# A change to a kernel

A Trainium2 kernel in raw Bass. Each change is traced through the code before it is run; then its result is given, and at the end why.

## The inputs

From the reference program:

~~~python
D_MODEL = 2048
BATCH = 1
SEQ = 256
DEPTH = 1
DEC_BATCH = 1
DEC_SEQ = 1024
PAST_LEN = 512
GRID_W = 64
NA_HEADS = 16
HEAD_DIM = 64
NA_WIDTH = NA_HEADS * HEAD_DIM
POOL_WINDOWS = (2, 4, 8, 16)
N_POOL = len(POOL_WINDOWS)
POOL_WIDTH = D_MODEL // 2
POOL_GROUP = POOL_WIDTH // N_POOL
MIX_WIDTH = NA_WIDTH + POOL_WIDTH
IN_WIDTH = 3 * NA_WIDTH + POOL_WIDTH
NA_MAX_ROWS = 8
NA_COLS = 16
Q_BLOCK_ROWS_MAX = 8
Q_BLOCK_COLS = 16
CTX_Q_BLOCK = 128
N_EXPERTS = 16
EC_CAPACITY_FACTOR = 2
D_EXPERT = 1024
N_MOD = 6
RMS_EPS = 1e-6
NEG_INF = -1e30
kernel_name = "hybrid_na_pool_ec_diffusion_step"
_drawn_inputs = setup_inputs
def setup_inputs(seed: int = 0) -> dict:
    key = jax.random.key(seed)
    ks = jax.random.split(key, 20)
    nrm = lambda k, shape, s: jax.random.normal(k, shape, jnp.float32) * s
    return {
        'x_prompt': nrm(ks[0], (BATCH, SEQ, D_MODEL), 1.0),
        'x_sample': nrm(ks[1], (DEC_BATCH, DEC_SEQ, D_MODEL), 1.0),
        'cache_k': nrm(ks[2], (DEC_BATCH, DEPTH, PAST_LEN, NA_HEADS, HEAD_DIM), 1.0),
        'cache_v': nrm(ks[3], (DEC_BATCH, DEPTH, PAST_LEN, NA_HEADS, HEAD_DIM), 1.0),
        'c': nrm(ks[4], (DEC_BATCH, D_MODEL), 1.0),
        'c_ctx': nrm(ks[5], (D_MODEL,), 1.0),
        'w_mod': nrm(ks[6], (DEPTH, D_MODEL, N_MOD * D_MODEL), D_MODEL ** -0.5),
        'b_mod': nrm(ks[7], (DEPTH, N_MOD * D_MODEL), 0.02),
        'norm_mix': 1.0 + nrm(ks[8], (DEPTH, D_MODEL), 0.02),
        'norm_ffn': 1.0 + nrm(ks[9], (DEPTH, D_MODEL), 0.02),
        'w_in': nrm(ks[10], (DEPTH, D_MODEL, IN_WIDTH), D_MODEL ** -0.5),
        'rpb': nrm(ks[11], (DEPTH, NA_HEADS, 2 * NA_MAX_ROWS - 1, 2 * NA_COLS - 1), 0.1),
        'w_pool': nrm(ks[12], (DEPTH, N_POOL, POOL_GROUP, POOL_GROUP), POOL_GROUP ** -0.5),
        'pool_scale': 1.0 + nrm(ks[13], (DEPTH, POOL_WIDTH), 0.1),
        'w_out': nrm(ks[14], (DEPTH, MIX_WIDTH, D_MODEL), MIX_WIDTH ** -0.5),
        'w_router': nrm(ks[15], (DEPTH, D_MODEL, N_EXPERTS), D_MODEL ** -0.5),
        'w_gate': nrm(ks[16], (DEPTH, N_EXPERTS, D_MODEL, D_EXPERT), D_MODEL ** -0.5),
        'w_up': nrm(ks[17], (DEPTH, N_EXPERTS, D_MODEL, D_EXPERT), D_MODEL ** -0.5),
        'w_down': nrm(ks[18], (DEPTH, N_EXPERTS, D_EXPERT, D_MODEL), D_EXPERT ** -0.5),
        'norm_final': 1.0 + nrm(ks[19], (D_MODEL,), 0.02),
    }
def setup_inputs(seed=0):
    import zlib
    import numpy as np
    out = dict(_drawn_inputs(seed))
    spreads = {}
    factors = {'norm_mix': 2.837,
     'rpb': 8.0,
     'norm_final': 8.427,
     'cache_k': 8.0,
     'cache_v': 8.0,
     'norm_ffn': 4.887}
    for name, (base, spread) in spreads.items():
        noise = np.random.default_rng([zlib.crc32(name.encode()), seed]).standard_normal(out[name].shape)
        drawn = base * np.exp(spread * noise) if base else spread * noise
        out[name] = __import__('jax').numpy.asarray(drawn.astype(out[name].dtype))
    for name, factor in factors.items():
        out[name] = (out[name] * factor).astype(out[name].dtype)
    return out
~~~

## The kernel

This version passes the check below. Parts that the changes do not touch are left out, as marked.

~~~python
from contextlib import ExitStack
import numpy as np
import concourse.bass as bass
from concourse import mybir
ACT = mybir.ActivationFunctionType
ALU = mybir.AluOpType
AX = mybir.AxisListType
F32 = mybir.dt.float32
F32R = mybir.dt.float32r
U32 = mybir.dt.uint32
ds = bass.ds
P = 128
D = 2048
KD = D // P
LAT, CTX = 1024, 256
TOK = LAT + CTX
PAST = 512
H, DH = 16, 64
# ... lines 19 to 27 left out
E = 16
FE = 1024
KF = FE // P
CAP_L, CAP_C = 2 * LAT // E, 2 * CTX // E
CAP = CAP_L + CAP_C
EPS = 1e-6
# ... lines 34 to 36 left out
TPG = GT // P
CH = 4096
CW = CH // KD
# ... lines 40 to 46 left out
def block_diffusion_step(nc, xcat, condT, bmodT, normmT, normfT, nfin, poolsT, w_mod, w_in, wpool,
                         w_out, wrT, w_gate, w_up, w_down, kcT, vcache, biasE, masks, invcnt, identity,
                         y_prompt, y_sample, new_k, new_v):
    projT = nc.dram_tensor("projT", [IN_W, TOK], F32, kind="Internal").ap()
    mixhi_d = nc.dram_tensor("mixhi", [MIX_W, TOK], F32, kind="Internal").ap()
    mixlo_d = nc.dram_tensor("mixlo", [MIX_W, TOK], F32, kind="Internal").ap()
    mean_d = nc.dram_tensor("window_mean_less_u", [2 * (D - NA_W), TOK], F32, kind="Internal").ap()
    wp_d = nc.dram_tensor("w_pool_by_block", [D - NA_W, 2, P], F32, kind="Internal").ap()
    y_d = nc.dram_tensor("y_resid", [TOK, D], F32, kind="Internal").ap()
    xn_d = nc.dram_tensor("x_ffn_normed", [TOK, D], F32, kind="Internal").ap()
    with ExitStack() as top:
        def sem(name):
            return top.enter_context(nc.semaphore(name))
        def sb(name, shape, dt=F32):
            return top.enter_context(nc.sbuf_tensor(name, shape, dt))
        ps = top.enter_context(nc.psum_tensor("ps", [P, 8, 512], F32))
        ident = sb("ident", [P, P])
        modT = sb("modT", [P, 96, 2])
# ... lines 65 to 70 left out
        addT = sb("addT", [P, 2, KD])
        with nc.sbuf_tensor("xT", [P, KD, TOK], F32, side="right") as xT:
            mod_first(nc, sem, locals(), xT)
            input_projection(nc, sem, locals(), xT)
        attention(nc, sem, locals())
        output_projection(nc, sem, locals())
        with ExitStack() as route:
            top_route = route
            idxL = route.enter_context(nc.sbuf_tensor("idxL", [P, E + 1], U32))
# ... lines 80 to 85 stand in the diff
def w_chunk(w, col, width=CW):
    return w[:, ds(col, width)].rearrange("(k p) n -> p k n", p=P)
def mod_first(nc, sem, v, xT):
    ps, ident, modT, bmod, cT, nmT, mulT, addT, ones = (
        v[n] for n in ("ps", "ident", "modT", "bmod", "cT", "nmT", "mulT", "addT", "ones"))
    xcat = v["xcat"]
    NT = TOK // P
    NG = 4
    SL = 2 * D // CW // NG
    MB = CW // P
# ... lines 96 to 100 left out
    consts_in = sem("m_consts_in")
# ... lines 102 to 115 left out
    with ExitStack() as ctx:
        def sb(name, shape, dt=F32):
            return ctx.enter_context(nc.sbuf_tensor(name, shape, dt))
        raw = sb("m_raw", [P, SL, KD, CW])
# ... lines 120 to 122 left out
        junk = sb("m_junk", [P, D])
        stat = sb("m_stat", [P, 2, 2])
# ... lines 125 to 146 left out
        def _(act):
            def square(t):
                act.wait_ge(x_in[t % XS], 16 * (t // XS + 1))
                if t >= 2:
                    act.wait_ge(x_scaled, t - 1)
                nc.scalar.activation(junk[:], xt[:, t % XS, :], ACT.Square, accum_out=stat[:, t % 2, 0:1]
                                     ).then_inc(x_square, 1)
                act.wait_ge(x_rms, 3 * t + 1)
                nc.scalar.activation(stat[:, t % 2, 1:2], stat[:, t % 2, 0:1], ACT.Sqrt).then_inc(x_rms, 1)
# ... lines 156 to 218 left out
        def _(dve):
            nc.vector.memset(ones[:], 1.0)
            dve.wait_ge(cond_ready, 1)
            def scale_tile(t):
                st = stat[:, t % 2, :]
                dve.wait_ge(x_square, t + 1)
                nc.vector.tensor_scalar(st[:, 0:1], st[:, 0:1], 1.0 / D, EPS, ALU.mult, ALU.add).then_inc(x_rms, 1)
                dve.wait_ge(x_rms, 3 * t + 2)
                nc.vector.reciprocal(st[:, 0:1], st[:, 1:2]).then_inc(x_rms, 1)
                dve.wait_ge(x_rms, 3 * t + 3)
                nc.vector.tensor_scalar(xt[:, t % XS, :], xt[:, t % XS, :], st[:, 0:1], None, ALU.mult
                                        ).then_inc(x_scaled, 1)
# ... lines 231 to 256 left out
def input_projection(nc, sem, v, xT):
    ps, modT, bmod, cT, mulT, addT = (v[n] for n in ("ps", "modT", "bmod", "cT", "mulT", "addT"))
    projT, w_in, w_mod, ones = v["projT"], v["w_in"], v["w_mod"], v["ones"]
    NCH = IN_W // CW
    NQ = 4
    KQ = KD // NQ
    RING = 2
    MB0 = 2 * KD
    THIRDS = ((0, 512), (512, 512), (1024, 256))
# ... lines 266 to 269 left out
    w_loaded = [sem(f"p_w_loaded{s}") for s in range(RING)]
    w_hi_made = sem("p_w_hi_made")
    w_lo_made = sem("p_w_lo_made")
    piece_used = sem("p_piece_used")
# ... lines 274 to 280 left out
    with ExitStack() as ctx:
        def sb(name, shape, dt=F32):
            return ctx.enter_context(nc.sbuf_tensor(name, shape, dt))
# ... lines 284 to 286 left out
        raw = sb("p_raw", [P, RING, KQ, CW])
# ... lines 288 to 456 left out
def attention(nc, sem, v):
    ps, ident, projT, mean_d, wp_d = (v[n] for n in ("ps", "ident", "projT", "mean_d", "wp_d"))
# ... lines 459 to 462 left out
    CB = CTX // P
# ... lines 464 to 507 left out
    THIRDS = ((0, 512), (512, 512), (1024, 256))
# ... lines 509 to 520 left out
    with ExitStack() as ctx:
        def sb(name, shape, dt=F32):
            return ctx.enter_context(nc.sbuf_tensor(name, shape, dt))
# ... lines 524 to 536 left out
        V = sb("V", [P, 4, 4, P])
# ... lines 538 to 544 left out
        st = sb("a_st", [P, 4, 8])
        inv = sb("inv", [P, TOK])
# ... lines 547 to 549 left out
        mean = sb("a_mean", [P, 2, TOK])
# ... lines 551 to 558 left out
        def rows(section, j, first=0, n=TOK):
# ... lines 560 to 921 left out
        def _(pe):
# ... lines 923 to 991 left out
            def batch(j, n, pool=False):
# ... lines 993 to 995 left out
                if n < 4:
                    pe.wait_ge(v_laid, j * 4 + (n + 1))
                    tiles = [vL[:, n, rg * P:rg * P + P] for rg in range(4)]
                else:
                    pe.wait_ge(kx_in, j * 16 + 16)
                    tiles = [kx[:, b * P:b * P + P] for b in range(CB)]
# ... lines 1002 to 1027 left out
def output_projection(nc, sem, v):
    ps, ident, modT = v["ps"], v["ident"], v["modT"]
    xcat, w_out, y_d, mixhi_d, mixlo_d = (v[n] for n in ("xcat", "w_out", "y_d", "mixhi_d", "mixlo_d"))
    NCH = D // CW
    NP = 4
    SLOTS = 2 * NP
    gate_turned = sem("o_gate_turned")
    gate_read = sem("o_gate_read")
    mix_in = [sem(f"o_mix_in{q}") for q in range(4)]
    w_loaded = [sem(f"o_w_loaded{s}") for s in range(2)]
    w_hi_made = sem("o_w_hi_made")
    w_lo_made = sem("o_w_lo_made")
    piece_used = sem("o_piece_used")
# ... lines 1041 to 1045 left out
    with nc.sbuf_tensor("gate_row", [P, 2, D], F32) as gate_row:
        with ExitStack() as ctx:
            def sb(name, shape, dt=F32):
                return ctx.enter_context(nc.sbuf_tensor(name, shape, dt))
            mhi = sb("mhi", [P, KD, GT], F32R)
            mlo = sb("mlo", [P, KD, GT], F32R)
            raw = sb("o_raw", [P, 2, CH])
# ... lines 1053 to 1055 left out
            tmp = sb("o_tmp", [P, 2, CW])
# ... lines 1057 to 1065 left out
            def _(sp):
                def load_w(g, n, s):
                    sp.wait_ge(w_lo_made, g * (NCH * NP) + n * NP + NP)
                    sp.dma_start(slot(raw, s), w_chunk(w_out, n * CW)).then_inc(w_loaded[s], 16)
# ... lines 1070 to 1116 left out
            def _(dve):
# ... lines 1118 to 1132 left out
                def add_tile(g, n, t, s):
                    at = g * (NCH * TPG) + n * TPG + t
# ... lines 1135 to 1161 left out
            def _(pe):
                for c in range(2):
                    for b in range(4):
# ... lines 1165 to 1167 left out
                        for k in range(4):
                            col = modT[:, 32 + 4 * b + k, c:c + 1].broadcast_to([P, P])
# ... lines 1170 to 1181 left out
                def piece_there(g, i, s, q):
                    pe.wait_ge(w_lo_made, g * (NCH * NP) + i * (2 * NP) + (s * NP + q + 1 + SLOTS))
                def by_rows(g, i, s):
                    for k in range(KD):
# ... lines 1186 to 1194 left out
                        if k % 4 == 3 and k < KD - 1:
                            last.then_inc(piece_used, 1)
                def by_tiles(g, i, s):
                    for t in range(TPG):
                        free_bank(g, i, s, t)
                        for k in range(KD):
# ... lines 1201 to 1203 left out
                            if t == TPG - 1 and k % 4 == 3 and k < KD - 1:
                                last.then_inc(piece_used, 1)
                        last.then_inc(tile_done, 1)
                with pe.Fori(0, 2) as g:
                    by_rows(g, 0, 0)
                    by_tiles(g, 0, 1)
                    with pe.Fori(1, NCH // 2) as i:
                        for s in range(2):
# ... lines 1212 to 1414 stand in the diff
    NUP = 2 * FE // CW
    DW = CH // KF
    ND = D // DW
    NCH = NUP + ND
    NP = 4
    EP = NCH * NP
    SLOTS = 2 * NP
    NGR = 6
# ... lines 1423 to 1437 stand in the diff
    sum_read = sem("e_sum_read")
    sum_copied = sem("e_sum_copied")
    silu_made = sem("e_silu_made")
    h_made = sem("e_h_made")
    h_hi = sem("e_h_hi")
    h_lo = sem("e_h_lo")
    ys_made = sem("e_ys_made")
    affinity_set = sem("e_affinity_set")
    scattered = sem("e_scattered")
    ctx_low_copied = sem("e_ctx_low_copied")
    ctx_summed = sem("e_ctx_summed")
# ... lines 1449 to 1456 stand in the diff
        xg_c = sb("e_xg_c", [CAP_C, D])
        xs = sb("e_xs", [P, KD, 2 * CAP], F32R)
        tmp = sb("e_tmp", [P, XB, 3, CAP])
        gsum = sb("e_gsum", [P, 2, CAP])
        usum = sb("e_usum", [P, 2, CAP])
        gact = sb("e_gact", [P, 2, CAP])
        hf = sb("e_hf", [P, 2, CAP])
        h = sb("e_h", [P, KF, 2 * CAP], F32R)
        ys_l = sb("e_ys_l", [P, D])
        ys_c = sb("e_ys_c", [CAP_C, D])
        ctx_low = sb("e_ctx_low", [CAP_C, 2, DW])
        ctx_sum = sb("e_ctx_sum", [CAP_C, 2, DW])
        index_l = sb("e_index_l", [P, 1], U32)
        index_c = sb("e_index_c", [CAP_C, 1], U32)
        carried = sb("e_carried", [P, 1])
        aff_l = sb("e_aff_l", [P, 1])
        aff_c = sb("e_aff_c", [CAP_C, 1])
        block = ctx.enter_context(nc.Block())
        def piece(t, c, q):
            if c % NCH < NUP:
                b, half = divmod(q, 2)
                return t[:, c % 2, :].rearrange("p (k n) -> p k n", k=KD)[:, half * 8:half * 8 + 8, b * P:b * P + P]
            return t[:, c % 2, q * 1024:q * 1024 + 1024].rearrange("p (k n) -> p k n", k=8)
        @block.sync
# ... lines 1481 to 1496 stand in the diff
                nc.gpsimd.tensor_copy(index_l[:], idxL[:, ds(e, 1)]).then_inc(index_set, 1)
                nc.gpsimd.tensor_copy(index_c[:], idxC[0:CAP_C, ds(e, 1)]).then_inc(index_set, 1)
            def carry_waits():
                nc.gpsimd.tensor_tensor(carried[:], ident[:, 0:1], ident[:, 0:1], ALU.add)
            def gather():
                nc.gpsimd.indirect_dma_start(xg_l[:], None, xn_d, bass.IndirectOffsetOnAxis(index_l[:, 0:1], 0)
                                             ).then_inc(gathered, 16)
                nc.gpsimd.indirect_dma_start(xg_c[:], None, xn_d, bass.IndirectOffsetOnAxis(index_c[:, 0:1], 0)
                                             ).then_inc(gathered, 16)
            def add_to_y(e, indices_set):
# ... lines 1507 to 1510 left out
                for rows, index in ((ys_l, index_l), (ys_c, index_c)):
                    nc.gpsimd.indirect_dma_start(y_d, bass.IndirectOffsetOnAxis(index[:, 0:1], 0), rows[:], None,
                                                 compute_op=ALU.add).then_inc(scattered, 16)
# ... lines 1514 to 1530 left out
        def _(act):
# ... lines 1532 to 1568 left out
            def expert(e, last=False):
                for c in range(NCH):
# ... lines 1571 to 1588 left out
                    if c in (NUP + 1, NUP + 2) and not last:
                        modulate_xs(e + 1, TURNS[c - NUP - 1])
                        xs_high(e + 1, TURNS[c - NUP - 1])
                copy_ctx_low(e, ND - 1)
            make_hi(0, 0, range(NP))
            for groups in TURNS:
                modulate_xs(0, groups)
                xs_high(0, groups)
            with act.Fori(0, E - 1) as e:
                expert(e)
            expert(E - 1, True)
        @block.vector
# ... lines 1601 to 1610 stand in the diff
                    nc.vector.tensor_tensor(piece(wlo, c, q), piece(raw, c, q), piece(whi, c, q).bitcast(F32),
                                            ALU.subtract).then_inc(w_lo_made, 1)
            def build_xs(n, groups):
                for r in groups:
                    k0, k1 = GROUPS[r]
                    dve.wait_ge(xs_hi, n * NGR + r + 1)
                    nc.vector.tensor_tensor(xs[:, k0:k1, CAP:2 * CAP], tmp[:, r % XB, 0:k1 - k0, :],
                                            xs[:, k0:k1, 0:CAP].bitcast(F32), ALU.subtract).then_inc(xs_made, 1)
            def add_halves(e, j, what, b):
                bank = 2 * what + b
                dve.wait_ge(piece_used, e * EP + (2 * j + what) * NP + 2 * b + 2 + SLOTS)
                if what and j:
                    dve.wait_ge(h_made, e * KF + 2 * (j - 1) + b + 1 + AHEAD)
                elif what:
                    dve.wait_ge(h_made, e * KF + AHEAD)
                out = (gsum, usum)[what][:, b, :]
                nc.vector.tensor_copy(out, ps[:, bank, CAP:2 * CAP]).then_inc(sum_copied, 1)
                dve.wait_ge(sum_copied, e * (2 * NUP) + 4 * j + bank + 1)
                nc.vector.tensor_tensor(out, out, ps[:, bank, 0:CAP], ALU.add).then_inc(sum_read, 1)
            def multiply(e, j, b):
                dve.wait_ge(silu_made, e * KF + 2 * j + b + 1)
                dve.wait_ge(sum_read, e * (2 * NUP) + 4 * j + 2 + b + 1 + AHEAD)
                nc.vector.tensor_tensor(hf[:, b, :], gact[:, b, :], usum[:, b, :], ALU.mult).then_inc(h_made, 1)
            def h_low(e, j, b):
                dve.wait_ge(h_hi, e * KF + 2 * j + b + 1)
# ... lines 1636 to 1638 left out
                nc.vector.tensor_tensor(h[:, 2 * j + b, CAP + CAP_C:2 * CAP], full[:, 0:CAP_L], hi[:, 0:CAP_L],
                                        ALU.subtract).then_inc(h_lo, 1)
            def scale_ys(e, d):
                dve.wait_ge(piece_used, e * EP + (NUP + d) * NP + NP + SLOTS)
                cols = slice(d * DW, d * DW + DW)
                bank = 4 + (d % 2) * 2
# ... lines 1645 to 1654 left out
            def expert(e, last=False):
                for c in range(NCH):
# ... lines 1657 to 1668 left out
                    elif c == NUP:
                        h_low(e, KF // 2 - 1, 1)
                        dve.wait_ge(scattered, e * 32 + FIRST)
                        nc.vector.tensor_copy(aff_l[:], gL[:, ds(e, 1)]).then_inc(affinity_set, 1)
                        nc.vector.tensor_copy(aff_c[:], gC[0:CAP_C, ds(e, 1)]).then_inc(affinity_set, 1)
# ... lines 1674 to 1685 left out
                    elif c in (NUP + 1, NUP + 2) and not last:
                        build_xs(e + 1, TURNS[c - NUP - 1])
                scale_ys(e, ND - 1)
            make_lo(0, 0, range(NP))
            build_xs(0, range(NGR))
            with dve.Fori(0, E - 1) as e:
                expert(e)
# ... lines 1693 to 1706 stand in the diff
                    k0, k1 = GROUPS[r]
                    if r >= XB:
                        pe.wait_ge(xs_modulated, n * NGR + (r - XB + 1))
                    elif banks_free is not None and r == 0:
                        pe.wait_ge(sum_read, banks_free + AHEAD)
                    for k in range(k0, k1):
                        at = (k - k0) * CAP
                        nc.tensor.transpose(ps[:, r % XB, at:at + CAP_L], xg_l[:, k * P:k * P + P], ident[:])
                    for k in range(k0, k1):
                        at = (k - k0) * CAP
                        last = nc.tensor.transpose(ps[:, r % XB, at + CAP_L:at + CAP], xg_c[:, k * P:k * P + P],
                                                   ident[0:CAP_C, 0:CAP_C])
                    last.then_inc(xs_turned, 1)
            def expert(e, last_expert=False):
                for c in range(NCH):
                    s = c % 2
                    done = e * EP + c * NP + SLOTS
                    if c < NUP:
                        j = c // 2
                        if c == 0:
                            pe.wait_ge(xs_made, e * NGR + NGR)
                            pe.wait_ge(sum_read, e * (2 * NUP) + AHEAD)
                        for b in range(2):
                            bank = ps[:, 2 * s + b, :]
                            if j:
                                pe.wait_ge(sum_read, e * (2 * NUP) + 4 * (j - 1) + 2 * s + b + 1 + AHEAD)
                            for k in range(KD):
                                if k % 8 == 0:
                                    pe.wait_ge(w_lo_made, done + 2 * b + k // 8 + 1)
                                at = k * CW + b * P
# ... lines 1737 to 1741 left out
                                if k % 8 == 7:
                                    last.then_inc(piece_used, 1)
                    else:
# ... lines 1745 to 1747 left out
                        for k in range(KF):
                            if d == 0:
                                pe.wait_ge(h_lo, e * KF + k + 1)
                            if k % 2 == 0:
                                pe.wait_ge(w_lo_made, done + k // 2 + 1)
                            wh, wl = (w[:, s, k * DW:k * DW + DW] for w in (whi, wlo))
                            hh, hl = h[:, k, 0:CAP_L], h[:, k, CAP + CAP_C:2 * CAP]
                            for i, (x, w) in enumerate(((hh, wh), (hh, wl), (hl, wh))):
                                nc.tensor.matmul(bl, x, w, start=(k == 0 and i == 0), stop=(k == KF - 1 and i == 2))
                            parts = [(h[:, k, CAP_L:CAP + CAP_C], wh, 2 * CAP_C), (h[:, k, CAP_L:CAP], wl, CAP_C)]
                            for x, w, rows in parts if k < KF - 1 else parts[::-1]:
                                last = nc.tensor.matmul(bc[0:rows, :], x, w, start=(k == 0 and w is wh),
                                                        stop=(k == KF - 1 and w is wh))
                            if k % 2 == 1:
                                last.then_inc(piece_used, 1)
# ... lines 1763 to 1769 stand in the diff
def final_norm(nc, sem, v):
    y_d, nfin = v["y_d"], v["nfin"]
    NT = TOK // P
    SL = 3
    gain_in = sem("f_gain_in")
    y_in = [sem(f"f_y_in{s}") for s in range(SL)]
    y_square = sem("f_y_square")
    y_rms = sem("f_y_rms")
    y_made = sem("f_y_made")
    stored = [sem(f"f_stored{s}") for s in range(SL)]
    with ExitStack() as ctx:
        def sb(name, shape, dt=F32):
            return ctx.enter_context(nc.sbuf_tensor(name, shape, dt))
        gain = sb("f_gain", [P, D])
        yt = sb("f_yt", [P, SL, D])
        out = sb("f_out", [P, SL, D])
        junk = sb("f_junk", [P, 2, D])
        stat = sb("f_stat", [P, 2, 2])
        block = ctx.enter_context(nc.Block())
        @block.sync
        def _(sp):
            for t in range(NT):
                if t >= SL:
                    sp.wait_ge(y_made, t - SL + 1)
                sp.dma_start(yt[:, t % SL, :], y_d[t * P:t * P + P, :]).then_inc(y_in[t % SL], 16)
                if t == 0:
                    sp.dma_start(gain[:], nfin.broadcast_to([P, D])).then_inc(gain_in, 16)
# ... lines 1797 to 1815 left out
        def _(dve):
            dve.wait_ge(gain_in, 16)
            for t in range(NT):
                st = stat[:, t % 2, :]
# ... lines 1820 to 1899 left out
~~~

## The check

Each version is built for the chip and then run in the instruction-level simulator with its race detector on. The run must end, and the outputs must be finite and agree with the reference within bounds. A version can fail by a data race, a semaphore race, a deadlock, NaN or inf, wrong values, a read of memory that it has not written, or a refusal by the build. The simulator fills memory that was never written with NaN and refuses most reads of bytes that still belong to an earlier tile. The race detector takes semaphore waits and drains, with what follows from them, as order. Queue order serves between TensorE's matmuls and transposes, except in the row-tile case below; on another engine it does not order a compute instruction's write after an earlier compute instruction's read, whatever the distance. It also counts as data races, when nothing orders them, two engines on one PSUM bank and 32-partition quadrant, reads included; two matmuls from different row tiles of one tiling mode into one bank and quadrant; and two Pool instructions in which different Q7 cores both read or both write the same 16 partitions, the cores being counted from each operand's start partition. A wait on an engine's compute instruction covers its earlier compute instructions. Most reads of SBUF or PSUM bytes last written under another tensor's name are refused, padding included.

## Change 1, to the kernel above

~~~diff
--- before.py
+++ after.py
@@ -80,6 +80,9 @@
             idxC = route.enter_context(nc.sbuf_tensor("idxC", [P, E + 1], U32))
             gL = route.enter_context(nc.sbuf_tensor("gL", [P, E], F32))
             gC = route.enter_context(nc.sbuf_tensor("gC", [P, E], F32))
+            gate_row = route.enter_context(nc.sbuf_tensor("e_gate_row", [P, 2, D], F32))
+            raw = route.enter_context(nc.sbuf_tensor("e_raw", [P, 2, CH], F32))
+            w_loaded = [sem(f"e_w_loaded{s}") for s in range(2)]
             router(nc, sem, locals())
             experts(nc, sem, locals())
         final_norm(nc, sem, locals())
@@ -1212,203 +1215,267 @@
                             by_tiles(g, i, s)
 def router(nc, sem, v):
     ps, ident, modT, nfT, mulT, addT = (v[n] for n in ("ps", "ident", "modT", "nfT", "mulT", "addT"))
-    y_d, xn_d = v["y_d"], v["xn_d"]
+    y_d, xn_d, gate_row, raw, w_loaded = (v[n] for n in ("y_d", "xn_d", "gate_row", "raw", "w_loaded"))
     NT = TOK // P
+    HALF = LAT // 2
+    FT = NT // 2
+    ROWS3 = 96
     consts_in = sem("r_consts_in")
     consts_made = sem("r_consts_made")
-    y_in = [sem(f"r_y_in{s}") for s in range(2)]
+    y_in = [sem(f"r_y_in{s}") for s in range(NT // 2)]
     y_square = sem("r_y_square")
-    y_rms = sem("r_y_rms")
-    y_scaled = sem("r_y_scaled")
+    rms_step = sem("r_rms_step")
+    early_scaled = sem("r_early_scaled")
+    late_scaled = sem("r_late_scaled")
     y_turned = sem("r_y_turned")
-    turned_read = sem("r_turned_read")
+    front_read = sem("r_front_read")
+    back_read = sem("r_back_read")
     logits_done = sem("r_logits_done")
-    logits_read = sem("r_logits_read")
-    xn_stored = [sem(f"r_xn_stored{s}") for s in range(2)]
-    logits_turned = sem("r_logits_turned")
+    xn_stored = sem("r_xn_stored")
     soft_step = sem("r_soft_step")
-    exps_made = sem("r_exps_made")
     aff_turned = sem("r_aff_turned")
-    aff_read = sem("r_aff_read")
+    bank_copied = sem("r_bank_copied")
+    gate_turned = sem("r_gate_turned")
+    gate_read = sem("r_gate_read")
     pick_step = sem("r_pick_step")
+    merge_step = sem("r_merge_step")
     slots_turned = sem("r_slots_turned")
-    PICKS_C = 3 * (CAP_C // 8) + 2
-    PICKS = PICKS_C + 3 * (CAP_L // 8) + 2
     with ExitStack() as ctx:
         def sb(name, shape, dt=F32):
             return ctx.enter_context(nc.sbuf_tensor(name, shape, dt))
-        yt = sb("r_yt", [P, 2, D])
+        yt = sb("r_yt", [P, NT, D])
         yT = sb("r_yT", [P, 2, D])
-        junk = sb("r_junk", [P, 2, D])
-        stat = sb("r_stat", [P, 2, 2])
+        junk = sb("r_junk", [P, D])
+        sums = sb("r_sums", [P, NT])
+        mean = sb("r_mean", [P, NT])
+        root = sb("r_root", [P, NT])
+        rinv = sb("r_rinv", [P, NT])
         wr = sb("r_wr", [P, KD, E])
         wrm = sb("r_wrm", [P, 2, KD, E])
-        shift_l = sb("r_shift_logits", [E, 2])
-        logitsT = sb("r_logitsT", [E, TOK])
+        shift = sb("r_shift", [P, 2, E])
         soft = sb("r_soft", [P, NT, E])
         red = sb("r_red", [P, NT])
         inv = sb("r_inv", [P, NT])
-        affL = sb("r_affL", [E, LAT])
-        affC = sb("r_affC", [E, CTX])
+        byhalf = sb("r_byhalf", [P, HALF // P, ROWS3])
+        aff = sb("r_aff", [ROWS3, HALF])
+        top = sb("r_top", [ROWS3, CAP_L])
+        place = sb("r_place", [ROWS3, CAP_L], U32)
+        num = sb("r_num", [ROWS3, CAP_L])
+        topB = sb("r_topB", [E, CAP_L])
+        numB = sb("r_numB", [E, CAP_L])
+        first = sb("r_first", [E, CAP_L])
         topL = sb("r_topL", [E, CAP_L])
+        numL = sb("r_numL", [E, CAP_L])
         topC = sb("r_topC", [E, CAP_C])
-        placeL = sb("r_placeL", [E, CAP_L], U32)
-        placeC = sb("r_placeC", [E, CAP_C], U32)
-        numL = sb("r_numL", [E, CAP_L])
         numC = sb("r_numC", [E, CAP_C])
         block = ctx.enter_context(nc.Block())
         cond = [1 if t * P >= LAT else 0 for t in range(NT)]
+        lg = ps[:, 6, 0:NT * E].rearrange("p (t e) -> p t e", e=E)
         @block.sync
         def _(sp):
             sp.dma_start(wr[:], v["wrT"]).then_inc(consts_in, 16)
             for t in range(NT):
-                if t >= 2:
-                    sp.wait_ge(xn_stored[t % 2], 16 * (t // 2))
-                    sp.wait_ge(y_turned, 4 * (t - 1))
-                sp.dma_start(yt[:, t % 2, :], y_d[t * P:t * P + P, :]).then_inc(y_in[t % 2], 16)
+                if t >= FT:
+                    sp.wait_ge(y_in[t - FT], 16)
+                sp.dma_start(yt[:, t, :], y_d[t * P:t * P + P, :]).then_inc(y_in[t % FT], 16)
+            for c, name in enumerate(("w_gate", "w_up")):
+                sp.dma_start(raw[:, c, :].rearrange("p (k n) -> p k n", k=KD),
+                             v[name][0:1, :, 0:CW].rearrange("a (k p) n -> p (a k) n", p=P)
+                             ).then_inc(w_loaded[c], 16)
         @block.gpsimd
         def _(pool):
             for t in range(NT):
-                pool.wait_ge(y_scaled, t + 1)
-                pool.dma_start(xn_d[t * P:t * P + P, :], yt[:, t % 2, :]).then_inc(xn_stored[t % 2], 16)
-            for s in range(2):
-                pool.wait_ge(xn_stored[s], 16 * (NT // 2))
+                if t < FT:
+                    pool.wait_ge(early_scaled, t + 1)
+                else:
+                    pool.wait_ge(late_scaled, t - FT + 1)
+                pool.dma_start(xn_d[t * P:t * P + P, :], yt[:, t, :]).then_inc(xn_stored, 16)
+            pool.wait_ge(xn_stored, 16 * NT)
         @block.scalar
         def _(act):
             def square(t):
-                act.wait_ge(y_in[t % 2], 16 * (t // 2 + 1))
-                if t >= 2:
-                    act.wait_ge(y_rms, 3 * (t - 1))
-                nc.scalar.activation(junk[:, t % 2, :], yt[:, t % 2, :], ACT.Square, accum_out=stat[:, t % 2, 0:1]
-                                     ).then_inc(y_square, 1)
-                act.wait_ge(y_rms, 3 * t + 1)
-                nc.scalar.activation(stat[:, t % 2, 1:2], stat[:, t % 2, 0:1], ACT.Sqrt).then_inc(y_rms, 1)
-            square(0)
-            for t in range(NT):
-                if t + 1 < NT:
-                    square(t + 1)
-                for b in range(4):
+                act.wait_ge(y_in[t % FT], 16 * (t // FT + 1))
+                if t:
+                    act.wait_ge(y_square, t)
+                nc.scalar.activation(junk[:], yt[:, t, :], ACT.Square, accum_out=sums[:, t:t + 1]).then_inc(y_square, 1)
+            def front(t):
+                for b in range(2):
                     act.wait_ge(y_turned, 4 * t + b + 1)
                     if t >= 2 and b == 0:
-                        act.wait_ge(logits_done, t - 1)
+                        act.wait_ge(logits_done, t)
                     nc.scalar.activation(yT[:, t % 2, 512 * b:512 * b + 512], ps[:, b, :], ACT.Copy
-                                         ).then_inc(turned_read, 1)
-            act.wait_ge(soft_step, 2)
-            nc.scalar.activation(soft[:], soft[:], ACT.Exp).then_inc(exps_made, 1)
+                                         ).then_inc(front_read, 1)
+            def roots(half):
+                act.wait_ge(rms_step, 3 * half + 1)
+                f = slice(half * FT, half * FT + FT)
+                nc.scalar.activation(root[:, f], mean[:, f], ACT.Sqrt).then_inc(rms_step, 1)
+            for t in range(NT):
+                square(t)
+                front(t)
+                if t == FT:
+                    roots(0)
+            roots(1)
+            act.wait_ge(soft_step, 4)
+            nc.scalar.activation(soft[:], soft[:], ACT.Exp).then_inc(soft_step, 1)
+            act.wait_ge(rms_step, 6)
+            for t in range(FT, NT):
+                act.wait_ge(y_turned, 4 * t + 4)
+                nc.scalar.activation(yt[:, t, :], yt[:, t, :], ACT.Copy, scale=rinv[:, t:t + 1]).then_inc(late_scaled, 1)
+            for c in range(2):
+                for b in range(4):
+                    act.wait_ge(gate_turned, 4 * c + b + 1)
+                    nc.scalar.activation(gate_row[:, c, 512 * b:512 * b + 512], ps[:, b, :], ACT.Copy
+                                         ).then_inc(gate_read, 1)
         @block.tensor
         def _(pe):
-            pe.wait_ge(consts_made, 6)
-            for k in range(KD):
-                last = nc.tensor.matmul(ps[0:E, 6, 0:2], wr[:, k, :], addT[:, :, k], start=(k == 0),
-                                        stop=(k == KD - 1))
+            pe.wait_ge(consts_in, 16)
+            pe.wait_ge(consts_made, 4)
+            for c in range(2):
+                for k in range(KD):
+                    last = nc.tensor.matmul(ps[:, 7, c * E:c * E + E], addT[:, c, k:k + 1].broadcast_to([P, P]),
+                                            wr[:, k, :], start=(k == 0), stop=(k == KD - 1))
             last.then_inc(logits_done, 1)
             def logits(t):
-                pe.wait_ge(turned_read, 4 * t + 4)
-                if t >= 2:
-                    pe.wait_ge(logits_read, t)
+                pe.wait_ge(front_read, 2 * t + 2)
+                pe.wait_ge(back_read, 2 * t + 2)
+                if t == 0:
+                    pe.wait_ge(consts_made, 7)
                 for k in range(KD):
-                    last = nc.tensor.matmul(ps[0:E, 4 + t % 2, 0:P], wrm[:, cond[t], k, :],
-                                            yT[:, t % 2, k * P:k * P + P], start=(k == 0), stop=(k == KD - 1))
+                    last = nc.tensor.matmul(lg[:, t, :], yT[:, t % 2, k * P:k * P + P], wrm[:, cond[t], k, :],
+                                            start=(k == 0), stop=(k == KD - 1))
                 last.then_inc(logits_done, 1)
             for t in range(NT):
-                pe.wait_ge(y_scaled, t + 1)
+                pe.wait_ge(y_in[t % FT], 16 * (t // FT + 1))
                 for b in range(4):
                     if t:
-                        pe.wait_ge(turned_read, 4 * (t - 1) + b + 1)
+                        pe.wait_ge(front_read if b < 2 else back_read, 2 * (t - 1) + b % 2 + 1)
                     for k in range(4 * b, 4 * b + 4):
                         last = nc.tensor.transpose(ps[:, b, (k % 4) * P:(k % 4) * P + P],
-                                                   yt[:, t % 2, k * P:k * P + P], ident[:])
+                                                   yt[:, t, k * P:k * P + P], ident[:])
                     last.then_inc(y_turned, 1)
                 if t:
                     logits(t - 1)
             logits(NT - 1)
-            pe.wait_ge(logits_read, NT + 1)
-            for t in range(NT):
-                last = nc.tensor.transpose(ps[:, 7, t * E:t * E + E], logitsT[:, t * P:t * P + P], ident[0:E, 0:E])
-            last.then_inc(logits_turned, 1)
-            pe.wait_ge(soft_step, 5)
-            for b, tiles in enumerate(((0, 4), (4, 8), (8, 10))):
-                for t in range(*tiles):
-                    last = nc.tensor.transpose(ps[0:E, b, (t - tiles[0]) * P:(t - tiles[0] + 1) * P], soft[:, t, :],
-                                               ident[:])
-                last.then_inc(aff_turned, 1)
-            for n, (src, size) in enumerate(((topC, CAP_C), (numC, CAP_C), (topL, CAP_L), (numL, CAP_L))):
-                if n % 2 == 0:
-                    pe.wait_ge(pick_step, PICKS_C if n == 0 else PICKS)
-                nc.tensor.transpose(ps[0:size, 4 + n // 2, (n % 2) * E:(n % 2) * E + E], src[:], ident[0:E, 0:E]
-                                    ).then_inc(slots_turned, 1)
+            pe.wait_ge(soft_step, 10)
+            for j in range(HALF // P):
+                last = nc.tensor.transpose(ps[0:ROWS3, 4, j * P:j * P + P], byhalf[:, j, :], ident[:])
+            last.then_inc(aff_turned, 1)
+            for c in range(2):
+                for b in range(4):
+                    if c:
+                        pe.wait_ge(gate_read, b + 1)
+                    for k in range(4):
+                        col = modT[:, 5 * KD + 4 * b + k, c:c + 1].broadcast_to([P, P])
+                        last = nc.tensor.matmul(ps[:, b, k * P:k * P + P], col, ident[:], start=True, stop=True)
+                    last.then_inc(gate_turned, 1)
+            for n, (step, src, size) in enumerate(((5, topC, CAP_C), (5, numC, CAP_C), (9, topL, CAP_L),
+                                                   (9, numL, CAP_L))):
+                pe.wait_ge(merge_step, step)
+                nc.tensor.transpose(ps[0:size, 5, n * E:n * E + E], src[:], ident[0:E, 0:E]).then_inc(slots_turned, 1)
         @block.vector
         def _(dve):
             for c in range(2):
                 nc.vector.scalar_tensor_tensor(out=mulT[:, c, :], in0=modT[:, 4 * KD:5 * KD, c], scalar=1.0,
                                                in1=nfT[:], op0=ALU.add, op1=ALU.mult).then_inc(consts_made, 1)
                 nc.vector.tensor_copy(addT[:, c, :], modT[:, 3 * KD:4 * KD, c]).then_inc(consts_made, 1)
+            nc.vector.memset(byhalf[:], -1.0).then_inc(consts_made, 1)
             dve.wait_ge(consts_in, 16)
-            dve.wait_ge(consts_made, 4)
+            dve.wait_ge(consts_made, 5)
             for c in range(2):
                 nc.vector.tensor_tensor(wrm[:, c], wr[:], mulT[:, c, :].unsqueeze(2).broadcast_to([P, KD, E]),
                                         ALU.mult).then_inc(consts_made, 1)
-            def scale_tile(t):
-                st = stat[:, t % 2, :]
-                dve.wait_ge(y_square, t + 1)
-                nc.vector.tensor_scalar(st[:, 0:1], st[:, 0:1], 1.0 / D, EPS, ALU.mult, ALU.add).then_inc(y_rms, 1)
-                dve.wait_ge(y_rms, 3 * t + 2)
-                nc.vector.reciprocal(st[:, 0:1], st[:, 1:2]).then_inc(y_rms, 1)
-                dve.wait_ge(y_rms, 3 * t + 3)
-                nc.vector.tensor_scalar(yt[:, t % 2, :], yt[:, t % 2, :], st[:, 0:1], None, ALU.mult
-                                        ).then_inc(y_scaled, 1)
-            def add_shift(t):
-                dve.wait_ge(logits_done, t + 2)
-                nc.vector.tensor_scalar(logitsT[:, t * P:t * P + P], ps[0:E, 4 + t % 2, 0:P],
-                                        shift_l[:, cond[t]:cond[t] + 1], None, ALU.add).then_inc(logits_read, 1)
-            scale_tile(0)
             dve.wait_ge(logits_done, 1)
-            nc.vector.tensor_copy(shift_l[:], ps[0:E, 6, 0:2]).then_inc(logits_read, 1)
-            dve.wait_ge(logits_read, 1)
-            for t in range(1, NT):
-                scale_tile(t)
-                add_shift(t - 1)
-            add_shift(NT - 1)
-            lt = ps[:, 7, 0:NT * E].rearrange("p (t e) -> p t e", e=E)
-            dve.wait_ge(logits_turned, 1)
-            nc.vector.tensor_reduce(red[:], lt, AX.X, ALU.max).then_inc(soft_step, 1)
+            nc.vector.tensor_copy(shift[:].rearrange("p c e -> p (c e)"), ps[:, 7, 0:2 * E]).then_inc(bank_copied, 1)
+            def back(t):
+                for b in range(2, 4):
+                    dve.wait_ge(y_turned, 4 * t + b + 1)
+                    if t >= 2 and b == 2:
+                        dve.wait_ge(logits_done, t)
+                    nc.vector.tensor_copy(yT[:, t % 2, 512 * b:512 * b + 512], ps[:, b, :]).then_inc(back_read, 1)
+            def means(half):
+                f = slice(half * FT, half * FT + FT)
+                dve.wait_ge(y_square, half * FT + FT)
+                nc.vector.tensor_scalar(mean[:, f], sums[:, f], 1.0 / D, EPS, ALU.mult, ALU.add).then_inc(rms_step, 1)
+            def inverses(half):
+                f = slice(half * FT, half * FT + FT)
+                dve.wait_ge(rms_step, 3 * half + 2)
+                nc.vector.reciprocal(rinv[:, f], root[:, f]).then_inc(rms_step, 1)
+            def scale_early(t):
+                dve.wait_ge(rms_step, 3)
+                nc.vector.tensor_scalar(yt[:, t, :], yt[:, t, :], rinv[:, t:t + 1], None, ALU.mult
+                                        ).then_inc(early_scaled, 1)
+            for t in range(NT):
+                back(t)
+                if t == FT:
+                    means(0)
+                if t == FT + 1:
+                    inverses(0)
+                    scale_early(0)
+                    scale_early(1)
+                if t == FT + 2:
+                    scale_early(2)
+                    scale_early(3)
+                if t == FT + 3:
+                    scale_early(4)
+            means(1)
+            inverses(1)
+            dve.wait_ge(rms_step, 6)
+            dve.wait_ge(bank_copied, 1)
+            dve.wait_ge(logits_done, NT + 1)
+            nc.vector.tensor_tensor(soft[:], lg, rinv[:].unsqueeze(2).broadcast_to([P, NT, E]), ALU.mult
+                                    ).then_inc(soft_step, 1)
             dve.wait_ge(soft_step, 1)
-            nc.vector.tensor_tensor(soft[:], lt, red[:].unsqueeze(2).broadcast_to([P, NT, E]), ALU.subtract
+            for c, tiles in enumerate((slice(0, LAT // P), slice(LAT // P, NT))):
+                n = tiles.stop - tiles.start
+                last = nc.vector.tensor_tensor(soft[:, tiles, :], soft[:, tiles, :],
+                                               shift[:, c:c + 1, :].broadcast_to([P, n, E]), ALU.add)
+            last.then_inc(soft_step, 1)
+            dve.wait_ge(soft_step, 2)
+            nc.vector.tensor_reduce(red[:], soft[:], AX.X, ALU.max).then_inc(soft_step, 1)
+            dve.wait_ge(soft_step, 3)
+            nc.vector.tensor_tensor(soft[:], soft[:], red[:].unsqueeze(2).broadcast_to([P, NT, E]), ALU.subtract
                                     ).then_inc(soft_step, 1)
-            dve.wait_ge(exps_made, 1)
+            dve.wait_ge(soft_step, 5)
             nc.vector.tensor_reduce(red[:], soft[:], AX.X, ALU.add).then_inc(soft_step, 1)
-            dve.wait_ge(soft_step, 3)
+            dve.wait_ge(soft_step, 6)
             nc.vector.reciprocal(inv[:], red[:]).then_inc(soft_step, 1)
-            dve.wait_ge(soft_step, 4)
-            nc.vector.tensor_tensor(soft[:], soft[:], inv[:].unsqueeze(2).broadcast_to([P, NT, E]), ALU.mult
-                                    ).then_inc(soft_step, 1)
-            dve.wait_ge(aff_turned, 3)
-            nc.vector.tensor_copy(affC[:], ps[0:E, 2, 0:CTX]).then_inc(aff_read, 1)
-            for b in range(2):
-                nc.vector.tensor_copy(affL[:, 512 * b:512 * b + 512], ps[0:E, b, :]).then_inc(aff_read, 1)
-            dve.wait_ge(aff_read, 3)
-            done = 0
-            for aff, top, place, num, first, cap in ((affC, topC, placeC, numC, LAT, CAP_C),
-                                                     (affL, topL, placeL, numL, 0, CAP_L)):
-                for r in range(0, cap, 8):
-                    if r:
-                        dve.wait_ge(pick_step, done)
-                    nc.vector.max(top[:, r:r + 8], aff[:]).then_inc(pick_step, 1)
-                    dve.wait_ge(pick_step, done + 1)
-                    nc.vector.max_index(place[:, r:r + 8], top[:, r:r + 8], aff[:]).then_inc(pick_step, 1)
-                    dve.wait_ge(pick_step, done + 2)
-                    nc.vector.match_replace(aff[:], top[:, r:r + 8], aff[:], -1.0).then_inc(pick_step, 1)
-                    done += 3
-                nc.vector.tensor_copy(num[:], place[:]).then_inc(pick_step, 1)
-                dve.wait_ge(pick_step, done + 1)
-                nc.vector.tensor_scalar(num[:], num[:], float(first), None, ALU.add).then_inc(pick_step, 1)
-                done += 2
-                dve.wait_ge(pick_step, done)
-            for size, bank, gates, idx in ((CAP_C, 4, v["gC"], v["idxC"]), (CAP_L, 5, v["gL"], v["idxL"])):
-                dve.wait_ge(slots_turned, 2 * (bank - 3))
-                nc.vector.tensor_copy(gates[0:size, :], ps[0:size, bank, 0:E])
-                nc.vector.tensor_copy(idx[0:size, 0:E], ps[0:size, bank, E:2 * E])
-                nc.vector.tensor_copy(idx[0:size, E:E + 1], ps[0:size, bank, 2 * E - 1:2 * E])
+            dve.wait_ge(soft_step, 7)
+            for a, t0, n in ((0, 0, 4), (32, 4, 4), (64, 8, 2)):
+                nc.vector.tensor_tensor(byhalf[:, 0:n, a:a + E], soft[:, t0:t0 + n, :],
+                                        inv[:, t0:t0 + n].unsqueeze(2).broadcast_to([P, n, E]), ALU.mult
+                                        ).then_inc(soft_step, 1)
+            dve.wait_ge(aff_turned, 1)
+            nc.vector.tensor_copy(aff[:], ps[0:ROWS3, 4, :]).then_inc(bank_copied, 1)
+            dve.wait_ge(bank_copied, 2)
+            for r in range(CAP_L // 8):
+                at = slice(8 * r, 8 * r + 8)
+                if r:
+                    dve.wait_ge(pick_step, 3 * r)
+                nc.vector.max(top[:, at], aff[:]).then_inc(pick_step, 1)
+                dve.wait_ge(pick_step, 3 * r + 1)
+                nc.vector.max_index(place[:, at], top[:, at], aff[:]).then_inc(pick_step, 1)
+                dve.wait_ge(pick_step, 3 * r + 2)
+                nc.vector.match_replace(aff[:], top[:, at], aff[:], -1.0).then_inc(pick_step, 1)
+            dve.wait_ge(pick_step, 3 * (CAP_L // 8))
+            nc.vector.tensor_copy(num[:], place[:]).then_inc(merge_step, 1)
+            nc.vector.tensor_copy(topC[:], top[64:64 + E, 0:CAP_C]).then_inc(merge_step, 1)
+            nc.vector.tensor_copy(topB[:], top[32:32 + E, ::-1]).then_inc(merge_step, 1)
+            dve.wait_ge(merge_step, 3)
+            nc.vector.tensor_scalar(numB[:], num[32:32 + E, ::-1], float(HALF), None, ALU.add).then_inc(merge_step, 1)
+            nc.vector.tensor_scalar(numC[:], num[64:64 + E, 0:CAP_C], float(LAT), None, ALU.add).then_inc(merge_step, 1)
+            nc.vector.tensor_tensor(first[:], top[0:E, :], topB[:], ALU.is_ge).then_inc(merge_step, 1)
+            nc.vector.tensor_tensor(topL[:], top[0:E, :], topB[:], ALU.max)
+            dve.wait_ge(merge_step, 6)
+            nc.vector.tensor_tensor(numL[:], num[0:E, :], numB[:], ALU.subtract).then_inc(merge_step, 1)
+            dve.wait_ge(merge_step, 7)
+            nc.vector.tensor_tensor(numL[:], numL[:], first[:], ALU.mult).then_inc(merge_step, 1)
+            dve.wait_ge(merge_step, 8)
+            nc.vector.tensor_tensor(numL[:], numL[:], numB[:], ALU.add).then_inc(merge_step, 1)
+            for size, n, gates, idx in ((CAP_C, 0, v["gC"], v["idxC"]), (CAP_L, 2, v["gL"], v["idxL"])):
+                dve.wait_ge(slots_turned, n + 2)
+                nc.vector.tensor_copy(gates[0:size, :], ps[0:size, 5, n * E:n * E + E])
+                nc.vector.tensor_copy(idx[0:size, 0:E], ps[0:size, 5, n * E + E:n * E + 2 * E])
+                nc.vector.tensor_copy(idx[0:size, E:E + 1], ps[0:size, 5, n * E + 2 * E - 1:n * E + 2 * E])
 def experts(nc, sem, v):
     ps, ident, modT, mulT, addT = (v[n] for n in ("ps", "ident", "modT", "mulT", "addT"))
     y_d, xn_d, idxL, idxC, gL, gC = (v[n] for n in ("y_d", "xn_d", "idxL", "idxC", "gL", "gC"))
@@ -1423,15 +1490,13 @@
     XB = 4
     TURNS = (range(0, XB), range(XB, NGR))
     GROUPS = [(3 * r, min(3 * r + 3, KD)) for r in range(NGR)]
-    gate_turned = sem("e_gate_turned")
-    gate_read = sem("e_gate_read")
     index_set = sem("e_index_set")
     gathered = sem("e_gathered")
     xs_turned = sem("e_xs_turned")
     xs_modulated = sem("e_xs_modulated")
     xs_hi = sem("e_xs_hi")
     xs_made = sem("e_xs_made")
-    w_loaded = [sem(f"e_w_loaded{s}") for s in range(2)]
+    gate_row, raw, w_loaded = (v[n] for n in ("gate_row", "raw", "w_loaded"))
     w_hi_made = sem("e_w_hi_made")
     w_lo_made = sem("e_w_lo_made")
     piece_used = sem("e_piece_used")
@@ -1449,8 +1514,6 @@
     with ExitStack() as ctx:
         def sb(name, shape, dt=F32):
             return ctx.enter_context(nc.sbuf_tensor(name, shape, dt))
-        gate_row = sb("e_gate_row", [P, 2, D])
-        raw = sb("e_raw", [P, 2, CH])
         whi = sb("e_whi", [P, 2, CH], F32R)
         wlo = sb("e_wlo", [P, 2, CH], F32R)
         xg_l = sb("e_xg_l", [P, D])
@@ -1481,16 +1544,20 @@
         def _(sp):
             for s in (h_made, sum_read, ys_made):
                 sp.sem_inc(s, AHEAD)
-            with sp.Fori(0, E) as e:
+            def load_w(e, c):
+                if c < NUP:
+                    w, col, kb, width = v["w_up" if c % 2 else "w_gate"], (c // 2) * CW, KD, CW
+                else:
+                    w, col, kb, width = v["w_down"], (c - NUP) * DW, KF, DW
+                sp.wait_ge(w_lo_made, e * EP + c * NP + NP)
+                sp.dma_start(raw[:, c % 2, :].rearrange("p (k n) -> p k n", k=kb),
+                             w[ds(e, 1), :, col:col + width].rearrange("a (k p) n -> p (a k) n", p=P)
+                             ).then_inc(w_loaded[c % 2], 16)
+            for c in range(2, NCH):
+                load_w(0, c)
+            with sp.Fori(1, E) as e:
                 for c in range(NCH):
-                    if c < NUP:
-                        w, col, kb, width = v["w_up" if c % 2 else "w_gate"], (c // 2) * CW, KD, CW
-                    else:
-                        w, col, kb, width = v["w_down"], (c - NUP) * DW, KF, DW
-                    sp.wait_ge(w_lo_made, e * EP + c * NP + NP)
-                    sp.dma_start(raw[:, c % 2, :].rearrange("p (k n) -> p k n", k=kb),
-                                 w[ds(e, 1), :, col:col + width].rearrange("a (k p) n -> p (a k) n", p=P)
-                                 ).then_inc(w_loaded[c % 2], 16)
+                    load_w(e, c)
         @block.gpsimd
         def _(pool):
             def set_index(e):
@@ -1601,10 +1668,6 @@
         def _(dve):
             nc.vector.memset(tmp[:, 0, 0, :], 0.0).then_inc(piece_used, SLOTS)
             nc.vector.memset(tmp[:, 0, 1, :], 0.0).then_inc(w_lo_made, SLOTS)
-            for c in range(2):
-                for b in range(4):
-                    dve.wait_ge(gate_turned, 4 * c + b + 1)
-                    nc.vector.tensor_copy(gate_row[:, c, 512 * b:512 * b + 512], ps[:, 4 + b, :]).then_inc(gate_read, 1)
             def make_lo(e, c, pieces):
                 for q in pieces:
                     dve.wait_ge(w_hi_made, e * EP + c * NP + (q + 1))
@@ -1693,14 +1756,6 @@
             expert(E - 1, True)
         @block.tensor
         def _(pe):
-            for c in range(2):
-                for b in range(4):
-                    if c:
-                        pe.wait_ge(gate_read, b + 1)
-                    for k in range(4):
-                        col = modT[:, 5 * KD + 4 * b + k, c:c + 1].broadcast_to([P, P])
-                        last = nc.tensor.matmul(ps[:, 4 + b, k * P:k * P + P], col, ident[:], start=True, stop=True)
-                    last.then_inc(gate_turned, 1)
             def turn_xs(n, groups, banks_free):
                 pe.wait_ge(gathered, n * 32 + 32)
                 for r in groups:
@@ -1763,7 +1818,6 @@
                         if d < 2 and not last_expert:
                             turn_xs(e + 1, TURNS[d], (e + 1) * (2 * NUP))
             turn_xs(0, range(NGR), None)
-            pe.wait_ge(gate_read, 8)
             with pe.Fori(0, E - 1) as e:
                 expert(e)
             expert(E - 1, True)
~~~

### Trace

1. Hunks, in order.
- Main: `e_gate_row` (16 KiB per partition), `e_raw` (32 KiB) and `w_loaded` move up into the route scope.
- Router set-up: `yt` grows to ten tiles, statistics become per-tile columns, and `byhalf`, `aff`, `top`, `place`, `num` take 96 rows; semaphores are renamed.
- Router sync and gpsimd: ten resident loads, two expert weight chunks preloaded into `raw`, and stores counted on one `xn_stored`.
- Router scalar, tensor and vector: raw `y` is turned in banks 0 to 3, logits go to bank 6, shifts to bank 7, affinities to bank 4, gates to banks 0 to 3 again, and all slots to bank 5. The selection is done by halves and merged.
- Experts: three definitions are dropped, expert 0 loads from chunk 2, and the gate code is removed from vector and tensor.

2. Space. `yt` is 80 KiB, `yT` 16, `junk` 8, `raw` 32 and `gate_row` 16, in all 152 KiB. The small router tensors add roughly 12 KiB. Against about 208 KiB usable there is ample room for the printed top-level tensors. Semaphores: about eleven router names go, about fourteen come, and experts loses two, so the count hardly moves.

3. Loads. Is `y_in[s]` ambiguous? Tile 0 raises `y_in[0]` to 16. Tile 5 is issued after `sp.wait_ge(y_in[t - FT], 16)` and takes it to 32. Readers wait for `16 * (t // FT + 1)`: 16 for tile 4, 32 for tiles 5 and 9. Two DMAs are never in flight on one semaphore, which is the hazard that the DMA page of the Trainium skill describes.

4. Preload of `raw`. Chunks 0 and 1 raise `w_loaded[0]` and `w_loaded[1]` by 16 each. In experts `for c in range(2, NCH)` supplies the rest of expert 0, then `Fori(1, E)` the others, so totals match the old loop. Chunk 2 waits for `w_lo_made` of 2*4+4 = 12, which is the preset 8 plus the four pieces of chunk 0. The layout is the same `(k p)` view, under the name `e_raw`. The consumers' waits on `w_loaded` are in left-out lines.

5. First constants. `consts_made` goes 1 to 4 for `mulT` and `addT`, 5 for the memset of `byhalf`, and 7 after both `wrm`. The shift matmuls wait for 4 and `consts_in`; `logits(0)` waits for 7. Bank 7 takes two finished groups in columns 0:16 and 16:32. The vector copy waits for `logits_done` of 1, and nothing in the router writes bank 7 afterwards.

6. Turning loop. For t = 0, PE fills banks 0 to 3. ACT drains 0 and 1 (`front_read` 2), DVE drains 2 and 3 (`back_read` 2). For t = 1, bank 0 waits for `front_read` 1 and bank 3 for `back_read` 2; `logits(0)` then needs 2 and 2. For t = 5, `front` and `back` want `logits_done` 5, which is the shift plus logits 0 to 3, so slot 1 was released by `logits(3)`. At t = 9 the need is 9, given by `logits(7)`. PE issues `logits(t-2)` before turning tile t, so no cycle forms.

7. Bank 6 holds ten groups one after another. Each `start` clears bits and not data, as the PSUM page says, and earlier groups are closed, so their values stay. DVE reads it only after `logits_done` 11.

8. Statistics. `rms_step` runs: means(0) 1, roots(0) 2, inverses(0) 3, means(1) 4, roots(1) 5, inverses(1) 6. Each increment by the other engine sits behind a wait for the preceding value. ACT reaches roots(0) after front(5), and DVE posts 1 after back(5), which does not need roots. The wait is met.

9. In-place scaling. Could `scale_early(0)` overwrite `yt` before PE or ACT reads it? It follows back(6), which waited `y_turned` 28, past tile 4's 20. `y_square` 5 was awaited by means(0). `scale_early(4)` has the same cover. For tiles 5 to 9 ACT waits `rms_step` 6, which follows `y_square` 10, and `y_turned` 4t+4. Stores wait `early_scaled` or `late_scaled`, one engine each. These are ordered.

10. Softmax. `soft_step`: scaled logits 1, shift 2, max 3, subtract 4, ACT Exp 5, sum 6, reciprocal 7, three slices 8 to 10. ACT waits for 4 and DVE for 5. `shift` is covered by `bank_copied` 1, `rinv` by `rms_step` 6. Multiplying raw logits by `rinv` before adding the shift is the same algebra as before.

11. Affinity. `byhalf` columns 0:16, 32:48 and 64:80 take the first half, second half and context; the remainder is -1 by memset, so the PE transpose reads written bytes. Four [128, 96] blocks fill `ps[0:96, 4, :]`. The context rows have 256 real values and give 128 picks, of which 32 are used. `pick_step` rises 3 per round, to 48, with a wait between every pair.

12. Merge. With A descending and B reversed, max(A[i], B[127-i]) selects exactly the union's top 128. `numL` = (A-B)*first+B keeps the matching index. Two-input operations all start at partition 0, because `topB` and `numB` were moved down first, so the quadrant hazard does not arise. `merge_step`: 1, 2, 3, then `numB` 4, `numC` 5, `first` 6, the uncounted `topL`, then 7, 8, 9. PE's wait for 9 covers `topL`.

13. Gates. Banks 0 to 3 are rewritten after `front_read` and `back_read` 20 were awaited in `logits(9)`. For c = 1 the wait is `gate_read` b+1. ACT is the only reader, at `gate_turned` 4c+b+1. No clash with the bank 4 copy.

14. Slots. Formerly the context pair went to bank 4 and the latent pair to bank 5. Now `ps[0:size, 5, n * E:n * E + E]` puts all four in bank 5. PE: n = 0, 1 wait for `merge_step` 5 and raise `slots_turned` to 2; n = 2, 3 wait for `merge_step` 9 and nothing else. DVE: after issuing the increment to 9 it waits `slots_turned` 2, then runs `tensor_copy(gates[0:size, :], ps[0:size, 5, n * E:n * E + E])` and two index copies on partitions 0:32 of bank 5. Does anything hold PE's n = 2 until these copies finish? They carry no `then_inc`, and PE waits on no later DVE semaphore. Does anything hold the copies until n = 3 is done? Their wait is 2, not 4. So a PE write to bank 5, partitions 0:128, and DVE reads of bank 5, partitions 0:32, are unordered.

15. Distinct columns (0:32 against 32:64) do not help: the PSUM page says that a different address in the same bank and quadrant still collides. Both sides are released around the same moment, `merge_step` 9, so a real overlap is likely too.

16. Experts. The dropped `gate_read` wait goes with its removed producer; `gate_row` is now written by ACT in the router block. Nothing there precedes the router's fault.

17. Weighing. Waits, slots, merge arithmetic and space hold in the printed lines. The one uncovered pair is the latent slot transposes against the context slot copies in bank 5, unordered on every schedule. The reversed `::-1` reads are a small build doubt. The forecast is a data race in the form of a PSUM bank conflict.

Verdict before the run: it fails with a data race (chance of passing: 6 in 100).

### Result

The version failed with a data race.

~~~text
PsumBankConflict: PSUM bank conflict (core 0): PE WRITE(ps) and the earlier DVE READ(ps) both use PSUM bank 5, partitions 0-31, and nothing orders them: the earlier instruction is DVE instruction #2757 and engine PE is only synchronized with DVE instructions through #2754.
Prior Instruction I-9235 : DVE TensorCopy out=[dt.uint32@idxC_set+16:[[17, 32], [1, 1]]] in=[dt.float32@ps_set+2591:[[4096, 32], [1, 1]]] 
Current Instruction I-9018 :  PE Matmult wait:S[r_merge_step]>=9 out=[dt.float32@ps_set+2592:[[4096, 128], [1, 16]]] in=[dt.float32@ident_set:[[128, 16], [1, 16]], dt.float32@r_topL_set:[[128, 16], [1, 128]]] start_tensor_calc=True stop_tensor_calc=True is_transpose=True tile_size=(32, 128) tile_position=(0, 0)  update:S[r_slots_turned]++1
~~~

## Trying a fix

Step 14 found this. DVE #2757 reads column 31 of bank 5 (2591 = 5*512+31) into `idxC`; PE I-9018 writes `r_topL` at 2592, column 32. Its `r_merge_step` >= 9 covers DVE only through #2754. Restoring separate banks, 4 and 5, cures it without an added wait.

~~~diff
--- before.py
+++ after.py
@@ -1372,5 +1372,6 @@
                                                    (9, numL, CAP_L))):
                 pe.wait_ge(merge_step, step)
-                nc.tensor.transpose(ps[0:size, 5, n * E:n * E + E], src[:], ident[0:E, 0:E]).then_inc(slots_turned, 1)
+                nc.tensor.transpose(ps[0:size, 4 + n // 2, n * E:n * E + E], src[:], ident[0:E, 0:E]
+                                    ).then_inc(slots_turned, 1)
         @block.vector
         def _(dve):
@@ -1474,7 +1475,8 @@
             for size, n, gates, idx in ((CAP_C, 0, v["gC"], v["idxC"]), (CAP_L, 2, v["gL"], v["idxL"])):
                 dve.wait_ge(slots_turned, n + 2)
-                nc.vector.tensor_copy(gates[0:size, :], ps[0:size, 5, n * E:n * E + E])
-                nc.vector.tensor_copy(idx[0:size, 0:E], ps[0:size, 5, n * E + E:n * E + 2 * E])
-                nc.vector.tensor_copy(idx[0:size, E:E + 1], ps[0:size, 5, n * E + 2 * E - 1:n * E + 2 * E])
+                bank = 4 + n // 2
+                nc.vector.tensor_copy(gates[0:size, :], ps[0:size, bank, n * E:n * E + E])
+                nc.vector.tensor_copy(idx[0:size, 0:E], ps[0:size, bank, n * E + E:n * E + 2 * E])
+                nc.vector.tensor_copy(idx[0:size, E:E + 1], ps[0:size, bank, n * E + 2 * E - 1:n * E + 2 * E])
 def experts(nc, sem, v):
     ps, ident, modT, mulT, addT = (v[n] for n in ("ps", "ident", "modT", "mulT", "addT"))
~~~

Context slots now use bank 4 and latent slots bank 5, so DVE may copy the first pair while PE turns the second. Bank 4 held affinities, but `merge_step` 5 follows their copy, awaited as `bank_copied` 2. The latent copies wait for `slots_turned` 4, after the last write to bank 5. Counts and space are unchanged. The remaining risk is a hidden fault in the experts' left-out lines or in values, which is small against the closed conflict. Chance of passing: 88 in 100.

The patched version failed with a data race.

~~~text
RaceCondition: Single-core race (core 0)
WRITE(e_tmp) without proper synchronization with prior op WRITE(e_tmp) which is DVE instruction #2762, but this WRITE is only synchronized with DVE instructions through #2761.
Prior Instruction I-10015 : DVE Memset out=[dt.float32@e_tmp_set+160:[[1920, 128], [1, 160]]] mode=Const constant=0  update:S[e_w_lo_made]+=8
Current Instruction I-9466 : ACT Activation out=[dt.float32@e_tmp_set+160:[[1920, 128], [1, 128]]] in=[dt.float32@ps_set+160:[[4096, 128], [1, 128]], dt.float32@addT_set+1:[[32, 128], [1, 1]], dt.float32@mulT_set+1:[[32, 128], [1, 1]], 0] func=ActivationFunctionType.Identity 
~~~

### A second try, on top of the first

The bank 5 conflict is gone; the patch held, and another fault that it hid now shows. DVE #2762 is the preset `nc.vector.memset(tmp[:, 0, 1, :], 0.0).then_inc(w_lo_made, SLOTS)`, at offset 160, and I-9466 is the ACT write of that slice in `modulate_xs(0, groups)`. ACT is ordered only through #2761, the `piece_used` preset. Formerly SP waited for `w_lo_made` >= 4 before loading chunk 0, a count that only #2762 could supply, and ACT likely inherited it through `w_loaded[0]` in `make_hi`. The change issues that load in the router and begins at `range(2, NCH)`, so the link is lost. ACT must see `w_lo_made` at `SLOTS` before its first write of `tmp`. A wait there keeps the preload and supplies exactly that order; chunks 0 and 1 are the only ones preloaded.

~~~diff
--- before.py
+++ after.py
@@ -1660,4 +1660,5 @@
                         xs_high(e + 1, TURNS[c - NUP - 1])
                 copy_ctx_low(e, ND - 1)
+            act.wait_ge(w_lo_made, SLOTS)
             make_hi(0, 0, range(NP))
             for groups in TURNS:
~~~

DVE issues both presets before any wait, so ACT's wait for 8 must be met and cannot close a cycle. It covers #2762 and, being on one engine, #2761. Later `w_lo_made` increments come from DVE after the counted one, so they are safe. The open risk is a second link lost with the preload, such as SP's `AHEAD` presets of `h_made`, `sum_read` and `ys_made`, whose early waiters partly lie in left-out lines. The numbers have also not been compared yet. Chance of passing: 80 in 100.

The patched version passed the check.

The run confirms both patches together under the check; the patched version was not run on a chip. They cure both conflicts. In try 2, the route through `w_loaded[0]` and `make_hi` is a guess at left-out lines, and "so the link is lost" names one of two: `pe.wait_ge(gate_read, b + 1)` also put PE behind both presets before `turn_xs`. No further place to mend shows.

## Why change 1 failed

The deciding rule is in the first message and on the PSUM page: two engines on one bank and 32-partition quadrant need an order, whatever the columns. Before change 1, the context slots were in bank 4 and the latent slots in bank 5, so no wait between the pairs was needed.

On a chip the results could be harmed. The PSUM page reports `PSUM_COLLISION` and mostly wrong data for colliding reads. Whether the two overlap in time there is not run.

The second fault falls under another rule: two engines' writes to the same SBUF bytes need a wait that covers the earlier one. Besides the load that try 2 names, the gate handshake gave that order. DVE raised `gate_read` only after both presets of `tmp`, and PE waited for it in the pass with c = 1, before `turn_xs(0, range(NGR), None)`. ACT likely got the order through `xs_turned`, in left-out lines. The change moved the handshake into the router and so removed this route as well.

The trace in hindsight. The forecast was right about the first failure. Step 14 decided it: it asked what holds n = 2 until the copies finish and found that they carry no `then_inc`. Step 15 closed the escape through distinct columns.

Step 2 is false in "about eleven router names go, about fourteen come": counted one by one, nine semaphores go and thirteen come, which changes no conclusion. Step 1 has two slips of the same weight. Experts drops five definitions and not three (`gate_turned`, `gate_read`, the `w_loaded` list, `gate_row` and `raw`), and `byhalf` has 128 rows with 96 columns per block, not 96 rows.

The patched version keeps the loads, statistics, merge and gate code of steps 3 to 13, which settles those for the check. Step 17's "small build doubt" about `::-1` is also settled, since those reads stand in the patched version.

The trace missed the second fault. Step 4 counted the preload's increments and not the order that the old load of chunk 0 carried. Step 16 checked only `gate_row` and the dropped wait; it did not ask what else the removed gate handshake ordered, such as the opening memsets of `tmp`. Step 17 is therefore false in "The one uncovered pair": the memset of `tmp[:, 0, 1, :]` and ACT's write of the same bytes were uncovered too. The ACT lines that would show its waits are left out, but both removed routes start in printed ones.

To carry over. When results that had a PSUM bank each are packed into one, check that every later TensorE write to that bank is ordered against the other engine's reads of the earlier columns, one way or the other, wherever the two share a 32-partition quadrant. A semaphore raised before those reads does not cover them. When a load or a handshake moves to an earlier block, ask also which unrelated writes it ordered where it stood.
